# A change to a kernel

A Trainium2 kernel in Tile. Each change is traced through the code before it is run; then its result is given, and at the end why.

## The inputs

From the reference program:

~~~python
D_MODEL = 1024
BATCH = 1
SEQ = 512
DEPTH = 2
CHUNK = 64
N_MIXERS = 2
GLA_HEADS = 4
GLA_DK = D_MODEL // 2
GLA_DV = D_MODEL
GLA_DK_HEAD = GLA_DK // GLA_HEADS
GLA_DV_HEAD = GLA_DV // GLA_HEADS
GLA_GATE_RANK = 16
GLA_GATE_TAU = 16.0
GLA_IN_WIDTH = 2 * GLA_DK + 2 * GLA_DV + GLA_GATE_RANK
ATT_HEADS = 16
ATT_HEAD_DIM = D_MODEL // ATT_HEADS
LEFT_CHUNKS = 8
BAND = (LEFT_CHUNKS + 1) * CHUNK
MAX_REL = 128
N_REL = 2 * MAX_REL + 1
D_FF = 4 * D_MODEL
DEEPNORM_ALPHA = (2.0 * DEPTH) ** 0.25
DEEPNORM_BETA = (8.0 * DEPTH) ** -0.25
LN_EPS = 1e-5
RMS_EPS = 1e-6
NEG_INF = -1e30
N_GLA_LAYERS = (DEPTH + 1) // 2
N_ATT_LAYERS = DEPTH // 2
kernel_name = "hybrid_gla_chunkattn_deepnorm_adaln"
_drawn_inputs = setup_inputs
def setup_inputs(seed: int = 0) -> dict:
    key = jax.random.key(seed)
    ks = jax.random.split(key, 16)
    nrm = lambda k, shape, s: jax.random.normal(k, shape, jnp.float32) * s
    D = D_MODEL
    return {
        "x": nrm(ks[0], (BATCH, SEQ, D), 1.0),
        "c": nrm(ks[1], (BATCH, D), 1.0),
        "w_ada": nrm(ks[2], (DEPTH, D, 6 * D), 0.1 * D ** -0.5),
        "b_ada": nrm(ks[3], (DEPTH, 6 * D), 0.02),
        "ln_g": 1.0 + nrm(ks[4], (DEPTH, 2, D), 0.02),
        "ln_b": nrm(ks[5], (DEPTH, 2, D), 0.02),
        "gla_w_in": nrm(ks[6], (N_GLA_LAYERS, D, GLA_IN_WIDTH), D ** -0.5),
        "gla_w_gk2": nrm(ks[7], (N_GLA_LAYERS, GLA_GATE_RANK, GLA_DK), GLA_GATE_RANK ** -0.5),
        "gla_b_gk": nrm(ks[8], (N_GLA_LAYERS, GLA_DK), 0.1),
        "gla_g_norm": 1.0 + nrm(ks[9], (N_GLA_LAYERS, GLA_HEADS, GLA_DV_HEAD), 0.02),
        "gla_w_out": nrm(ks[10], (N_GLA_LAYERS, GLA_DV, D), DEEPNORM_BETA * GLA_DV ** -0.5),
        "att_w_in": nrm(ks[11], (N_ATT_LAYERS, D, 3 * D), D ** -0.5),
        "att_b_in": nrm(ks[12], (N_ATT_LAYERS, 3 * D), 0.02),
        "att_rel_bias": nrm(ks[13], (N_ATT_LAYERS, ATT_HEADS, N_REL), 0.2),
        "att_w_out": nrm(ks[14], (N_ATT_LAYERS, D, D), DEEPNORM_BETA * D ** -0.5),
        "ff_w1": nrm(jax.random.fold_in(ks[15], 0), (DEPTH, D, D_FF), D ** -0.5),
        "ff_w2": nrm(jax.random.fold_in(ks[15], 1), (DEPTH, D_FF, D), DEEPNORM_BETA * D_FF ** -0.5),
    }
def setup_inputs(seed=0):
    import zlib
    import numpy as np
    out = dict(_drawn_inputs(seed))
    spreads = {}
    factors = {'gla_b_gk': 6.713, 'gla_g_norm': 8.0, 'att_b_in': 7.867, 'att_rel_bias': 7.52}
    for name, (base, spread) in spreads.items():
        noise = np.random.default_rng([zlib.crc32(name.encode()), seed]).standard_normal(out[name].shape)
        drawn = base * np.exp(spread * noise) if base else spread * noise
        out[name] = __import__('jax').numpy.asarray(drawn.astype(out[name].dtype))
    for name, factor in factors.items():
        out[name] = (out[name] * factor).astype(out[name].dtype)
    return out
~~~

## The kernel

This version passes the check below. Parts that the changes do not touch are left out, as marked.

~~~python
from contextlib import ExitStack
import concourse.bass as bass
import concourse.tile as tile
import concourse.bass_isa as bass_isa
from concourse import mybir
from concourse.masks import make_identity
from concourse._compat import with_exitstack
F32 = mybir.dt.float32
F32R = mybir.dt.float32r
U32 = mybir.dt.uint32
AF = mybir.ActivationFunctionType
ALU = mybir.AluOpType
AX = mybir.AxisListType
P = 128
D = 1024
S = 512
KT = D // P
HT = S // 2
ALPHA = 4.0 ** 0.25
LN_EPS = 1e-5
RMS_EPS = 1e-6
NEG = -1e30
TAU = 16.0
C_ADA = 0
C_LNG = 96
C_LNB = 128
C_BGK = 160
C_GN = 164
C_BQ = 172
C_BK = 180
N_COL = 188
SH1, SC1, G1, SH2, SC2, G2 = range(6)
@with_exitstack
def trunk(ctx, tc, xT, c, ada, cols, gk1, gk2, w_qk, w_v, w_g, w_go, a_qk, a_v, a_bv, a_tab,
          a_win, a_o, f1, f2, out):
    nc = tc.nc
    V, A, G, T = nc.vector, nc.scalar, nc.gpsimd, nc.tensor
    const = ctx.enter_context(tc.tile_pool(name="const", bufs=1))
    xpool = ctx.enter_context(tc.tile_pool(name="xpool", bufs=1))
    act = ctx.enter_context(tc.tile_pool(name="act", bufs=26))
    rawp = ctx.enter_context(tc.tile_pool(name="rawp", bufs=5))
    wp = ctx.enter_context(tc.tile_pool(name="wp", bufs=4))
    psp = ctx.enter_context(tc.tile_pool(name="psp", bufs=8, space=bass.MemoryType.PSUM))
    uid = [0]
    def nm(s):
        uid[0] += 1
        return f"{s}{uid[0]}"
    def bank():
        return psp.tile([P, S], F32, tag="ps", name=nm("ps"))
    def act_r():
        return act.tile([P, 2, S], F32R, tag="act", name=nm("ar"))
    def act_f():
        return act.tile([P, 2, S], F32, tag="act", name=nm("af"))
    def tt(eng, o, a, b, op):
        eng.tensor_tensor(out=o, in0=a, in1=b, op=op)
    def stt(o, a, s, b, op0, op1):
        V.scalar_tensor_tensor(out=o, in0=a, scalar=s, in1=b, op0=op0, op1=op1)
    def lo_of(eng, o, x, hi):
        eng.tensor_tensor(out=o, in0=x, in1=hi.bitcast(F32), op=ALU.subtract)
    def mm3(ps, lhs, rhs, start, stop):
        T.matmul(ps, lhs[0], rhs[0], start=start, stop=False)
        T.matmul(ps, lhs[0], rhs[1], start=False, stop=False)
        T.matmul(ps, lhs[1], rhs[0], start=False, stop=stop)
    def tab_ln():
        A.preload_act_table_set("natural_log_exp_and_others")
    col = const.tile([P, N_COL], F32, name="col")
    csil = act.tile([P, D], F32, tag="act", name="csil")
    nc.sync.dma_start(out=csil, in_=c.to_broadcast([P, D]))
    nc.sync.dma_start(out=col, in_=cols)
    A.activation(out=csil, in_=csil, func=AF.Silu)
    tab_ln()
    xs = [xpool.tile([P, S], F32, name=f"x{k}") for k in range(KT)]
    mods = const.tile([P, 2, 48], F32, name="mods")
    eps_rms = const.tile([P, 1], F32, name="eps_rms")
    ident = const.tile([P, P], F32, name="ident")
    ones_c = const.tile([P, P], F32, name="ones_c")
    ones_h = const.tile([P, P], F32, name="ones_h")
    for l in range(2):
        for t in (SC1, G1, SC2, G2):
            b = C_ADA + l * 48 + t * 8
            G.tensor_scalar(out=col[:, b:b + 8], in0=col[:, b:b + 8], scalar1=1.0, scalar2=None, op0=ALU.add)
    def ada_unit(l, t, k):
        raw = rawp.tile([P, D], F32, tag="raw", name=nm("raw"))
        nc.sync.dma_start(out=raw, in_=ada[l, t * 8 + k])
        i = t * 8 + k
        V.scalar_tensor_tensor(out=raw, in0=raw, scalar=1.0, in1=csil, op0=ALU.mult, op1=ALU.mult,
                               accum_out=mods[:, l, i:i + 1])
        tt(V, mods[:, l, i:i + 1], mods[:, l, i:i + 1], col[:, C_ADA + l * 48 + i:C_ADA + l * 48 + i + 1], ALU.add)
    def mod(l, t, k):
        return mods[:, l, t * 8 + k:t * 8 + k + 1]
    plan = []
    state = {"pos": 0, "look": 0}
    ready_w, ready_f = [], []
    def emit_unit():
        kind, what = plan[state["pos"]]
# ... lines 96 to 99 left out
        raw = rawp.tile([P, D], F32, tag="raw", name=nm("raw"))
        nc.sync.dma_start(out=raw, in_=what)
        if kind == "f":
            hi = act.tile([P, D], F32R, tag="act", name=nm("fhi"))
            lo = act.tile([P, D], F32R, tag="act", name=nm("flo"))
        else:
            hi = wp.tile([P, D], F32R, tag="whi", name=nm("whi"))
            lo = wp.tile([P, D], F32R, tag="wlo", name=nm("wlo"))
        A.copy(out=hi, in_=raw)
        lo_of(G if kind == "p" else V, lo, raw, hi)
        (ready_f if kind == "f" else ready_w).append((hi, lo))
    def fill(n=None):
        n = state["look"] if n is None else n
        while len(ready_w) < n and state["pos"] < len(plan):
            emit_unit()
    def next_w(f=True):
        fill(1)
        r = ready_w.pop(0)
        if f:
            fill()
        return r
    def add_units(units, adas=(), per=1, kind="w"):
        adas = list(adas)
        for u in units:
            plan.append((kind, u))
            for _ in range(per):
                if adas:
                    plan.append(("a", adas.pop(0)))
        for a in adas:
            plan.append(("a", a))
    def add_out(units, fgs, adas=()):
        adas = list(adas)
        for i, u in enumerate(units):
# ... lines 133 to 136 left out
            if adas and i < 4:
                plan.append(("a", adas.pop(0)))
        for a in adas:
            plan.append(("a", a))
    def ada_list(l, *ts):
        return [(l, t, k) for t in ts for k in range(8)]
    for k in range(KT):
        plan.append(("a", (0, SH1, k)))
        plan.append(("a", (0, SC1, k)))
        plan.append(("p", w_qk[k]))
    add_units([w_v[k] for k in range(8)], ada_list(0, G1))
    add_units([w_g[k] for k in range(8)], ada_list(0, SC2), kind="p")
    fg1 = lambda l: [f1[l, m] for m in range(4)]
    plan += [("a", x) for x in ada_list(0, SH2)]
    add_out([w_go[k] for k in range(8)], fg1(0))
    def add_mlp(l, fgs, ad):
        ad = list(ad)
        add_units([f1[l, m] for m in range(4, 8)], ad[:8], 2)
        rest = [u for g in range(3) for u in [f2[l, g * 8 + m] for m in range(8)] + [f1[l, g * 8 + 8 + m] for m in range(8)]]
        add_units(rest, ad[8:])
        add_out([f2[l, 24 + m] for m in range(8)], fgs)
# ... lines 158 to 162 left out
    add_mlp(1, [], [])
    def wk(w, k, n=P):
        return w[0][:, k * n:(k + 1) * n], w[1][:, k * n:(k + 1) * n]
    def uk(u, k, lo=0, hi=S):
        return u[k][:, 0, lo:hi], u[k][:, 1, lo:hi]
    def mtile(u):
        w = next_w()
        ps = bank()
        for k in range(KT):
            mm3(ps, wk(w, k), uk(u, k), k == 0, k == KT - 1)
        return ps
    def ln_cols(l, i, nxt):
        r = {}
        g = col[:, C_LNG + (l * 2 + i) * 8:C_LNG + (l * 2 + i) * 8 + 8]
        b = col[:, C_LNB + (l * 2 + i) * 8:C_LNB + (l * 2 + i) * 8 + 8]
        r["g"], r["b"] = g, b
        if nxt is not None:
            nl, sh, sc = nxt
            mS = mods[:, nl, sc * 8:sc * 8 + 8]
            mH = mods[:, nl, sh * 8:sh * 8 + 8]
            a1 = const.tile([P, 8], F32, name=nm("a1"))
            b1 = const.tile([P, 8], F32, name=nm("b1"))
            tt(G, a1, g, mS, ALU.mult)
            tt(G, b1, b, mS, ALU.mult)
            tt(G, b1, b1, mH, ALU.add)
            ag = const.tile([P, 8], F32, name=nm("ag"))
            ab = const.tile([P, 8], F32, name=nm("ab"))
            G.tensor_scalar(out=ag, in0=g, scalar1=ALPHA, scalar2=None, op0=ALU.mult)
            G.tensor_scalar(out=ab, in0=b, scalar1=ALPHA, scalar2=None, op0=ALU.mult)
            r.update(a=a1, b1=b1, ag=ag, ab=ab)
        return r
    cur = {}
    def boundary(src, l, gt, open_lnt, mk_cols, fg_evac, events=None, final=False):
        acc = act_f()
        accz, accq = acc[:, 0, :], acc[:, 1, :]
        shs = act_f()
        shift = shs[:, 0, :]
        nsq = [0]
        def sq_of(x, n):
            q = shs[:, 1, 0:n]
            if n < S:
                nsq[0] += 1
                q = shs[:, 1, (nsq[0] % 2) * HT:(nsq[0] % 2 + 1) * HT]
            A.activation(out=q, in_=x, func=AF.Square)
            return q
        pss, wts, left = {}, {}, {}
        def part(m, ks):
            if m not in pss:
                wts[m] = next_w()
                pss[m] = bank()
                left[m] = KT
            for k in ks:
                mm3(pss[m], wk(wts[m], k), uk(src, k), left[m] == KT, left[m] == 1)
                left[m] -= 1
        def ev(m):
            stt(xs[m], pss[m], mod(l, gt, m), xs[m], ALU.mult, ALU.add)
            if m == 1:
                tt(V, accz, xs[0], xs[1], ALU.add)
        def shift_mm():
            pm = bank()
            T.matmul(pm, ones_h, accz, start=True, stop=True)
            A.copy(out=shift, in_=pm)
            for j in (4, 5, 6, 7, 0, 1):
                tt(G, xs[j], xs[j], shift, ALU.subtract)
        for e in (events or [(0, range(8)), (1, range(8)), (2, range(8)), (3, range(8))]):
            if callable(e):
                e()
                continue
            part(*e)
            m = e[0]
            if left[m] == 0:
                if m == 2:
                    shift_mm()
                ev(m)
        lnt = open_lnt()
        lnc = mk_cols()
        ws = [next_w(False) for _ in range(4)]
        for m in (2, 3):
            tt(V, xs[m], xs[m], shift, ALU.subtract)
        tt(V, accz, xs[0], xs[1], ALU.add)
        A.activation(out=accq, in_=xs[0], func=AF.Square)
        tt(G, accq, accq, sq_of(xs[1], S), ALU.add)
        for m in (2, 3):
            tt(V, accz, accz, xs[m], ALU.add)
            tt(G, accq, accq, sq_of(xs[m], S), ALU.add)
        def half_mm(m, hf, ps, j):
            o = ps[:, j * HT:(j + 1) * HT]
            for k in range(KT):
                mm3(o, wk(ws[m - 4], k), uk(src, k, hf * HT, (hf + 1) * HT), k == 0, k == KT - 1)
        def half_ev(m, hf, ps, j):
            hs = slice(hf * HT, (hf + 1) * HT)
            xh = xs[m][:, hs]
            stt(xh, ps[:, j * HT:(j + 1) * HT], mod(l, gt, m), xh, ALU.mult, ALU.add)
            q = sq_of(xh, HT)
            tt(V, accz[:, hs], accz[:, hs], xh, ALU.add)
            tt(V if m == 7 else G, accq[:, hs], accq[:, hs], q, ALU.add)
        st = {}
        def tl(tag, bufs=2):
            return lnt.tile([P, HT], F32, tag=tag, bufs=bufs, name=nm(tag))
        def stats1(hf):
            h0 = hf * HT
            ps = bank()
            dm = ps[:, 0:HT]
            qm = ps[:, HT:S]
            T.matmul(dm, ones_c, accz[:, h0:h0 + HT], start=True, stop=True)
            T.matmul(qm, ones_c, accq[:, h0:h0 + HT], start=True, stop=True)
            d2 = tl("d2")
            A.activation(out=d2, in_=dm, func=AF.Square)
            ve = tl("ve", 1)
            stt(ve, qm, LN_EPS, d2, ALU.add, ALU.subtract)
            ln = tl("d2")
            A.activation(out=ln, in_=ve, func=AF.Ln)
            y0 = tl("y0", 1)
            A.activation(out=y0, in_=ln, func=AF.Exp, scale=-0.5)
            st[hf] = dm, ve, y0
        def stats2(hf):
            dm, ve, y0 = st[hf]
            t = tl("d2")
            tt(V, t, y0, y0, ALU.mult)
            stt(t, t, -0.5, ve, ALU.mult, ALU.mult)
            y = tl("y")
            stt(y, t, 1.5, y0, ALU.add, ALU.mult)
            nmr = tl("nmr")
            stt(nmr, dm, -1.0, y, ALU.mult, ALU.mult)
            st[hf] = y, nmr
        un = None if final else [act_r() for _ in range(KT)]
        def apply(hf, ks):
            hs = slice(hf * HT, (hf + 1) * HT)
            y, nmr = st[hf]
            for k in ks:
                xh = xs[k][:, hs]
                odd = k % 2 == 1
                tt(G if odd else V, xh, xh, y, ALU.mult)
                tt(G if odd and final else V, xh, xh, nmr, ALU.add)
                if final:
                    o = tl("u", 4)
                    A.activation(out=o, in_=xh, func=AF.Identity, scale=lnc["g"][:, k:k + 1], bias=lnc["b"][:, k:k + 1])
                    nc.sync.dma_start(out=out[k * P:(k + 1) * P, hs], in_=o)
                else:
                    a1, b1 = lnc["a"][:, k:k + 1], lnc["b1"][:, k:k + 1]
                    u = tl("u", 4)
                    V.tensor_scalar(out=u, in0=xh, scalar1=a1, scalar2=b1, op0=ALU.mult, op1=ALU.add)
                    A.activation(out=un[k][:, 0, hs], in_=xh, func=AF.Identity, scale=a1, bias=b1)
                    lo_of(V, un[k][:, 1, hs], u, un[k][:, 0, hs])
        pa = [bank(), bank()]
        for m in range(4, 8):
            half_mm(m, 0, pa[(m - 4) // 2], m % 2)
            if m % 2:
                half_ev(m - 1, 0, pa[(m - 4) // 2], 0)
                half_ev(m, 0, pa[(m - 4) // 2], 1)
        pb = [bank(), bank()]
        half_mm(4, 1, pb[0], 0)
        stats1(0)
        stats2(0)
        half_mm(5, 1, pb[0], 1)
        apply(0, (0, 1))
        half_ev(4, 1, pb[0], 0)
        half_ev(5, 1, pb[0], 1)
        half_mm(6, 1, pb[1], 0)
        half_mm(7, 1, pb[1], 1)
        apply(0, (2, 3))
        if final:
            apply(0, (4, 5, 6, 7))
            half_ev(6, 1, pb[1], 0)
            half_ev(7, 1, pb[1], 1)
            stats1(1)
            stats2(1)
            apply(1, range(8))
            return None
        half_ev(6, 1, pb[1], 0)
        half_ev(7, 1, pb[1], 1)
        fw = [ready_f.pop(0) for _ in range(4)]
        def fg(hf, pf, ks):
            for k in ks:
                for i in range(4):
                    mm3(pf[i // 2][:, (i % 2) * HT:(i % 2 + 1) * HT], wk(fw[i], k), uk(un, k, hf * HT, (hf + 1) * HT),
                        k == 0 and i % 2 == 0, k == KT - 1 and i % 2 == 1)
        fa = [bank(), bank()]
        fg(0, fa, (0, 1))
        stats1(1)
# ... lines 343 to 350 left out
        for hf, pf in ((0, fa), (1, fb)):
# ... lines 352 to 356 left out
    def gla():
        es = ExitStack()
        gc = es.enter_context(tc.tile_pool(name="gc", bufs=1))
        gt = es.enter_context(tc.tile_pool(name="gt", bufs=2))
        gk2_sb = gc.tile([48, S], F32, name="gk2_sb")
        gk_raw = gc.tile([P, KT, 16], F32, name="gk_raw")
        gk_sb = gc.tile([48, S], F32, name="gk_sb")
        rmask = gc.tile([P, S], F32, name="rmask")
        sel = gc.tile([P, S], F32, name="sel")
        at = [gc.tile([P, S], F32, name=f"at{i}") for i in range(2)]
        u = [act_r() for _ in range(KT)]
        pss = [bank() for _ in range(8)]
        for k in range(KT):
            nc.sync.dma_start(out=xs[k], in_=xT[k * P:(k + 1) * P, :])
            w = next_w()
            A.activation(out=u[k][:, 0, :], in_=xs[k], func=AF.Identity, scale=mod(0, SC1, k), bias=mod(0, SH1, k))
            uf = gt.tile([P, S], F32, tag="t1", name=nm("uf"))
            V.tensor_scalar(out=uf, in0=xs[k], scalar1=mod(0, SC1, k), scalar2=mod(0, SH1, k), op0=ALU.mult, op1=ALU.add)
            lo_of(V, u[k][:, 1, :], uf, u[k][:, 0, :])
            for m in range(8):
                mm3(pss[m], wk(w, m), uk(u, k), k == 0, k == KT - 1)
            if k == 1:
                G.memset(gk2_sb, 0.0)
                nc.sync.dma_start(out=gk2_sb[0:16, :], in_=gk2)
                nc.sync.dma_start(out=gk2_sb[32:48, :], in_=gk2)
                nc.sync.dma_start(out=gk_raw, in_=gk1)
                gk_t = wp.tile([P, D], F32R, tag="whi", name="gk_w")
                G.memset(gk_t.bitcast(F32), 0.0)
# ... lines 385 to 403 left out
        for h in range(4):
            A.activation(out=qk[h][:, 0, :], in_=pss[h], func=AF.Copy, scale=float(P) ** -0.5)
            V.tensor_copy(qk[h][:, 1, :], pss[4 + h])
        pg = bank()
        for k in range(KT):
            for i in range(2):
                T.matmul(pg, gk_w[:, k, :], u[k][:, i, :], start=(k == 0 and i == 0), stop=(k == KT - 1 and i == 1))
        A.copy(out=gk_sb, in_=pg[0:48, :])
        for k in range(KT):
            G.tensor_scalar(out=xs[k], in0=xs[k], scalar1=ALPHA, scalar2=None, op0=ALU.mult)
        v = [act_f() for _ in range(4)]
        vf = [t.rearrange("p a b -> p (a b)") for t in v]
        qf, q2, dec = {}, {}, {}
        def prep(h):
            pz = bank()
            T.matmul(pz, gk2_sb[:, h * P:(h + 1) * P], gk_sb, start=True, stop=True)
            bcol = col[:, C_BGK + h:C_BGK + h + 1]
            e = gt.tile([P, S], F32, tag="t1", name=nm("e"))
            A.activation(out=e, in_=pz, func=AF.Abs, bias=bcol)
            L = gt.tile([P, S], F32, tag="t2", name=nm("L"))
            V.tensor_scalar(out=L, in0=pz, scalar1=bcol, scalar2=0.0, op0=ALU.add, op1=ALU.min)
            A.activation(out=e, in_=e, func=AF.Exp, scale=-1.0)
            A.activation(out=e, in_=e, func=AF.Ln, bias=1.0)
            tt(V, L, L, e, ALU.subtract)
            cum = gt.tile([P, 4, P], F32, tag="t3", name=nm("cum"))
            cumf = cum.rearrange("p b t -> p (b t)")
            V.tensor_tensor_scan(out=cumf, data0=rmask, data1=L, initial=0.0, op0=ALU.mult, op1=ALU.add)
            M = gt.tile([P, 4, P], F32, tag="t2", name=nm("M"))
            Mf = M.rearrange("p b t -> p (b t)")
            tt(V, M, cum, cum[:, :, 63:64].to_broadcast([P, 4, P]), ALU.subtract)
            dd = gc.tile([P, 3], F32, name=nm("dec"))
            tt(V, dd, M[:, 0:3, 127:128].rearrange("p a b -> p (a b)"),
               cum[:, 1:4, 63:64].rearrange("p a b -> p (a b)"), ALU.add)
            e1 = gt.tile([P, S], F32, tag="t1", name=nm("e1"))
            e2 = gt.tile([P, S], F32, tag="t3", name=nm("e2"))
# ... lines 439 to 448 left out
        kts, rss, pos_, sgs, sqs = {}, {}, {}, {}, {}
        def s1(h):
            f, b = qf[h], q2[h]
            pf, pb, pt = bank(), bank(), bank()
            for j in range(4):
                js = slice(j * P, (j + 1) * P)
                T.matmul(pf[:, js], f[:, 1, js], f[:, 0, js], start=True, stop=True)
            for j in range(4):
                js = slice(j * P, (j + 1) * P)
                T.matmul(pb[:, js], b[:, 1, js], b[:, 0, js], start=True, stop=True)
            for j in range(3):
                js = slice(j * P, (j + 1) * P)
                T.transpose(out=pt[:, js], in_=f[:, 1, js], identity=ident)
            a = at[h % 2]
            a3 = a.rearrange("p (b t) -> p b t", t=P)
            pf3 = pf.rearrange("p (b t) -> p b t", t=P)
            A.copy(out=a[0:64, :], in_=pf[0:64, :])
            A.copy(out=a3[64:128, :, 64:128], in_=pf3[64:128, :, 64:128])
            kt = gt.tile([P, 3 * P], F32, tag="kt", bufs=2, name=nm("kt"))
            A.copy(out=kt, in_=pt[:, 0:3 * P])
            V.copy_predicated(a, sel.bitcast(U32), pb)
            kts[h] = kt
        def s2(h):
            pu = [bank(), bank()]
            ra = act_f().rearrange("p a b -> p (a b)")
            rs = []
            for j in range(3):
                o = pu[j // 2][:, (j % 2) * 256:(j % 2) * 256 + 256]
                T.matmul(o, kts[h][:, j * P:(j + 1) * P], vf[j][:, h * 256:(h + 1) * 256], start=True, stop=True)
            for j in range(3):
                o = pu[j // 2][:, (j % 2) * 256:(j % 2) * 256 + 256]
                r = ra[:, j * 256:(j + 1) * 256]
                if j == 0:
                    V.tensor_scalar(out=r, in0=o, scalar1=dec[h][:, 0:1], scalar2=None, op0=ALU.mult)
                else:
                    tt(V, r, o, rs[-1], ALU.add)
                    V.tensor_scalar(out=r, in0=r, scalar1=dec[h][:, j:j + 1], scalar2=None, op0=ALU.mult)
                rs.append(r)
            rss[h] = rs
        def s3(h):
            f, a, rs, sg = qf[h], at[h % 2], rss[h], sgs[h]
            sq = []
            for d in range(2):
                ps = bank()
                for j in range(4):
                    js = slice(j * P, (j + 1) * P)
                    c0 = h * 256 + d * P
                    T.matmul(ps[:, js], vf[j][:, c0:c0 + P], a[:, js], start=True, stop=(j == 0))
                    if j:
                        T.matmul(ps[:, js], rs[j - 1][:, d * P:(d + 1) * P], f[:, 0, js], start=False, stop=True)
                s = gt.tile([P, S], F32, tag="t1", name=nm("s"))
                A.activation(out=s, in_=ps, func=AF.Square)
                stt(sg[:, d, :], ps, col[:, C_GN + h * 2 + d:C_GN + h * 2 + d + 1], sg[:, d, :], ALU.mult, ALU.mult)
                sq.append(s)
            sqa = gt.tile([P, S], F32, tag="t3", name=nm("sqa"))
            tt(V, sqa, sq[0], sq[1], ALU.add)
            sqs[h] = sqa
        o = []
        def s4(h):
            pm = bank()
            T.matmul(pm, ones_h, sqs[h], start=True, stop=True)
            y0 = gt.tile([P, S], F32, tag="t3", name=nm("y0"))
            A.activation(out=y0, in_=pm, func=AF.Ln, bias=eps_rms)
            A.activation(out=y0, in_=y0, func=AF.Exp, scale=-0.5)
            ve = gt.tile([P, S], F32, tag="t2", name=nm("ve"))
            V.tensor_scalar(out=ve, in0=pm, scalar1=RMS_EPS, scalar2=None, op0=ALU.add)
            t = gt.tile([P, S], F32, tag="t1", name=nm("t"))
            tt(V, t, y0, y0, ALU.mult)
            stt(t, t, -0.5, ve, ALU.mult, ALU.mult)
            stt(y0, t, 1.5, y0, ALU.add, ALU.mult)
            for d in range(2):
                r = act_r()
                tt(V, sgs[h][:, d, :], sgs[h][:, d, :], y0, ALU.mult)
                A.copy(out=r[:, 0, :], in_=sgs[h][:, d, :])
                lo_of(V, r[:, 1, :], sgs[h][:, d, :], r[:, 0, :])
                o.append(r)
        def gproj(m):
            if m % 2 == 0:
                sgs[m // 2] = act_f()
            ps = mtile(u)
            A.activation(out=sgs[m // 2][:, m % 2, :], in_=ps, func=AF.Silu)
        def vpass(n, hooks):
            pv = [bank() for _ in range(4)]
            for j in range(4):
                w = next_w()
                for kk in range(2):
                    k = 2 * j + kk
                    for i in range(4):
                        mm3(pv[i], uk(u, k, i * P, (i + 1) * P), wk(w, kk, S), k == 0, k == KT - 1)
                hooks[j]()
            for i in range(4):
                if i % 2:
                    V.tensor_copy(v[i][:, n, :], pv[i])
                else:
                    A.copy(out=v[i][:, n, :], in_=pv[i])
        nop = lambda: None
        vpass(0, [lambda h=h: prep(h) for h in range(4)])
# ... lines 546 to 553 left out
        gproj(3)
        s3(1)
        s1(3)
        tab_ln()
        s4(0)
        gproj(4)
        s2(3)
# ... lines 561 to 563 left out
        gproj(6)
        gproj(7)
        s3(3)
        tab_ln()
        s4(2)
        ev = [(0, range(6)), lambda: s4(3), (1, range(6)), (2, range(6)), (0, (6, 7)), (1, (6, 7)), (2, (6, 7)), (3, range(8))]
        return o, ev, es
    qs, ks = [None] * 8, [None] * 8
    bq8 = const.tile([P, 8], F32, name="bq8")
    def evac_qk(p, is_k, ps, h0, h1):
        lst = ks if is_k else qs
        if lst[p] is None:
            lst[p] = act_r()
        t = lst[p]
        f = cur["tmp"].tile([P, S], F32, tag="h32", bufs=2, name=nm("f"))
        if is_k:
            b, sc = col[:, C_BK + p:C_BK + p + 1], 1.0
        else:
            b, sc = bq8[:, p:p + 1], 0.125
        A.activation(out=f[:, h0:h1], in_=ps, func=AF.Identity, scale=sc, bias=b)
        A.copy(out=t[:, 0, h0:h1], in_=f[:, h0:h1])
        lo_of(V, t[:, 1, h0:h1], f[:, h0:h1], t[:, 0, h0:h1])
    def att(u):
        es = ExitStack()
        ac = es.enter_context(tc.tile_pool(name="ac", bufs=1))
        ab_ = es.enter_context(tc.tile_pool(name="ab", bufs=2))
        cur["tmp"] = ab_
        vt = [ac.tile([P, 8, 192], F32, name=f"vt{i}") for i in range(4)]
        for i in range(4):
            G.memset(vt[i][:, :, 64:128], 1.0)
        tab_c = ac.tile([P, 16], F32, name="tab_c")
        nc.sync.dma_start(out=tab_c, in_=a_tab.to_broadcast([P, 16]))
        def load_bias(h, t):
            nc.sync.dma_start(out=t, in_=a_win[h])
            G.tensor_scalar(out=t, in0=t, scalar1=tab_c[:, h:h + 1], scalar2=None, op0=ALU.subtract)
            G.memset(t[64:128, 0:64], NEG)
        W = [S, 384, 256, P]
        st, mbs, sps = {}, {}, {}
        def s_mm(h):
            p, r0 = h // 2, (h % 2) * 64
            rows = slice(r0, r0 + 64)
            q, k = qs[p], ks[p]
            pss = []
            for j in range(4):
                ps = bank()
                n = max(W[j], 256)
                mm3(ps[:, 0:n], (k[rows, 0, j * P:(j + 1) * P], k[rows, 1, j * P:(j + 1) * P]),
                    (q[rows, 0, S - n:S], q[rows, 1, S - n:S]), True, True)
                pss.append(ps)
            sps[h] = pss
        def s_a(h):
            sA, sB = act_f(), act_f()
            b = sB[:, 0, 256:S]
            load_bias(h, b)
            sAf = sA.rearrange("p a b -> p (a b)")
            s = [sAf[:, 0:S], sAf[:, S:S + 384], sB[:, 0, 0:256], sAf[:, S + 384:2 * S]]
            for j in range(4):
                ps = sps[h][j]
                off = max(W[j], 256) - W[j]
                nb = min(W[j], 256)
                tt(V, s[j][:, 0:nb], ps[:, off:off + nb], b[:, 0:nb], ALU.add)
                if W[j] > 256:
                    A.copy(out=s[j][:, 256:W[j]], in_=ps[:, 256:W[j]])
            mx = sB[:, 1, :]
            A.copy(out=mx[:, 0:P], in_=s[0][:, 0:P])
            tt(V, mx[:, P:S], s[0][:, P:S], s[1], ALU.max)
            tt(V, mx[:, 256:S], mx[:, 256:S], s[2], ALU.max)
            tt(V, mx[:, 384:S], mx[:, 384:S], s[3], ALU.max)
            mb = ab_.tile([P, S], F32, tag="mb", name=nm("mb"))
            G.partition_all_reduce(mb, mx, P, bass_isa.ReduceOp.max)
            tt(G, s[0], s[0], mb, ALU.subtract)
            st[h] = (s, sAf)
            mbs[h] = mb
        def s_b(h):
            s, sAf = st[h]
            mb = mbs[h]
            tt(V, s[1], s[1], mb[:, P:S], ALU.subtract)
            tt(V, s[2], s[2], mb[:, 256:S], ALU.subtract)
            tt(V, s[3], s[3], mb[:, 384:S], ALU.subtract)
            A.activation(out=sAf, in_=sAf, func=AF.Exp)
            A.activation(out=s[2], in_=s[2], func=AF.Exp)
        def pv(h):
            p = h // 2
            c0 = (h % 2) * 64
            ps = bank()
            s = st[h][0]
            for j in range(4):
                T.matmul(ps[:, j * P:S], vt[j][:, p, c0:c0 + P], s[j], start=(j == 0), stop=(j == 3))
            return ps
        o = []
        def finish(p, pa, pb):
            s = ab_.tile([P, S], F32, tag="h32", name=nm("s"))
            A.copy(out=s[0:64, :], in_=pa[64:128, :])
            A.copy(out=s[64:128, :], in_=pb[0:64, :])
            y = ab_.tile([P, S], F32, tag="mb", name=nm("y"))
            A.activation(out=y, in_=s, func=AF.Ln)
            A.activation(out=y, in_=y, func=AF.Exp, scale=-1.0)
            tt(V, s, s, y, ALU.mult)
            V.tensor_scalar(out=s, in0=s, scalar1=-1.0, scalar2=2.0, op0=ALU.mult, op1=ALU.add)
            tt(V, y, y, s, ALU.mult)
            tt(V, s[0:64, :], pa[0:64, :], y[0:64, :], ALU.mult)
            tt(V, s[64:128, :], pb[64:128, :], y[64:128, :], ALU.mult)
            r = act_r()
            A.copy(out=r[:, 0, :], in_=s)
            lo_of(V, r[:, 1, :], s, r[:, 0, :])
            o.append(r)
        bv = act_f()
        nc.sync.dma_start(out=bv.rearrange("p a b -> p (a b)"), in_=a_bv.to_broadcast([P, D]))
        def vpass(n, hooks):
            pvb = [bank() for _ in range(4)]
            for j in range(4):
                w = next_w()
                for kk in range(2):
                    k = 2 * j + kk
                    for i in range(4):
                        mm3(pvb[i], uk(u, k, i * P, (i + 1) * P), wk(w, kk, S), k == 0, k == KT - 1)
                hooks[j]()
            for i in range(4):
                ov = vt[i][:, n * 4:(n + 1) * 4, :].rearrange("p a (b c) -> p a b c", c=64)[:, :, 0:3:2, :]
                tt(V, ov, pvb[i].rearrange("p (a b c) -> p a b c", b=2, c=64),
                   bv[:, n, :].rearrange("p (a b c) -> p a b c", b=2, c=64), ALU.add)
        def both(*fs):
            def f():
                for x in fs:
                    x()
            return f
        nop = lambda: None
        vpass(0, [nop, nop, lambda: s_mm(0), lambda: s_a(0)])
        vpass(1, [lambda: s_mm(1), both(lambda: s_b(0), lambda: s_a(1)), nop, lambda: s_b(1)])
        for p in range(6):
            pq = mtile(u)
            s_mm(2 * p + 2)
            evac_qk(p + 2, 0, pq, 0, S)
            s_a(2 * p + 2)
            pk = mtile(u)
            s_mm(2 * p + 3)
            evac_qk(p + 2, 1, pk, 0, S)
            s_b(2 * p + 2)
            s_a(2 * p + 3)
            pa = pv(2 * p)
            pb = pv(2 * p + 1)
            finish(p, pa, pb)
            s_b(2 * p + 3)
        hold = {}
        def e_s(h):
            return both(lambda: s_mm(h), lambda: s_a(h))
        def e_pv(h):
            def f():
                hold[h] = pv(h)
            return f
        ev = [e_s(14), (0, range(5)), both(lambda: s_mm(15), lambda: s_b(14), lambda: s_a(15)), e_pv(12), e_pv(13),
              lambda: finish(6, hold[12], hold[13]), lambda: s_b(15), (1, range(6)), (0, (5, 6)), (2, range(6)),
# ... lines 716 to 718 left out
    def mlp_fns():
        hs = []
        def evac_h(i, ps, h0, h1):
            if i == len(hs):
                hs.append(act_r())
            h = hs[i]
            f = cur["tmp"].tile([P, S], F32, tag="h32", bufs=2, name=nm("h32"))
            r = cur["tmp"].tile([P, S], F32, tag="r32", bufs=2, name=nm("r32"))
            A.activation(out=r[:, h0:h1], in_=ps, func=AF.Relu)
            tt(V, f[:, h0:h1], r[:, h0:h1], r[:, h0:h1], ALU.mult)
            A.copy(out=h[:, 0, h0:h1], in_=f[:, h0:h1])
            lo_of(V, h[:, 1, h0:h1], f[:, h0:h1], h[:, 0, h0:h1])
        def run(u, l):
            for g in range(4):
                for m in range(8):
                    if g or m >= 4:
                        evac_h(g * 8 + m, mtile(u), 0, S)
                cur = hs[g * 8:g * 8 + 8]
                if g < 3:
                    for m in range(8):
                        ps = mtile(cur)
                        stt(xs[m], ps, mod(l, G2, m), xs[m], ALU.mult, ALU.add)
            return hs[24:]
        return evac_h, run
    def opener(es, n):
        def f():
            if es is not None:
                es.close()
            e = ExitStack()
            cur["es"] = e
            cur["tmp"] = e.enter_context(tc.tile_pool(name=f"lnt{n}", bufs=1))
            return cur["tmp"]
        return f
    def same():
        return cur["tmp"]
    G.tensor_scalar(out=bq8, in0=col[:, C_BQ:C_BQ + 8], scalar1=0.125, scalar2=None, op0=ALU.mult)
    o, ev, es = gla()
    evac_h, run = mlp_fns()
    u = boundary(o, 0, G1, opener(es, 0), lambda: ln_cols(0, 0, (0, SH2, SC2)), evac_h, ev)
    hs = run(u, 0)
    u = boundary(hs, 0, G2, same, lambda: ln_cols(0, 1, (1, SH1, SC1)),
                 lambda i, ps, h0, h1: evac_qk(i // 2, i % 2, ps, h0, h1))
    cur["es"].close()
    o, ev, es = att(u)
    evac_h, run = mlp_fns()
    u = boundary(o, 1, G1, opener(es, 1), lambda: ln_cols(1, 0, (1, SH2, SC2)), evac_h, ev)
    hs = run(u, 1)
    boundary(hs, 1, G2, same, lambda: ln_cols(1, 1, None), None, final=True)
    cur["es"].close()
def kernel(**inputs):
# ... lines 769 to 773 left out
    def mt(w):
        k, m = w.shape
        return w.reshape(k // (8 * P), 8, P, m // P, P).transpose(0, 3, 2, 1, 4).reshape(-1, P, 8 * P)
    def half(w):
        return w.reshape(4, 2, P, 2, S).transpose(3, 0, 2, 1, 4).reshape(8, P, 2 * S)
# ... lines 779 to 781 left out
    tab = a["att_rel_bias"][0]
# ... lines 783 to 806 left out
    args = [nc.dram_tensor(k, v.shape, mybir.dt.from_np(v.dtype), kind="ExternalInput").ap() for k, v in d.items()]
    args.append(nc.dram_tensor("out", (D, S), F32, kind="ExternalOutput").ap())
# ... lines 809 to 813 left out
~~~

## The check

Each version is built for the chip and then run in the instruction-level simulator with its race detector on. The run must end, and the outputs must be finite and agree with the reference within bounds. A version can fail by a data race, a semaphore race, a deadlock, NaN or inf, wrong values, a read of memory that it has not written, or a refusal by the build. The simulator fills memory that was never written with NaN and refuses most reads of bytes that still belong to an earlier tile. Tile gives a tile its slot at its first write; tiles of one tag take their slots in the order in which the code first writes them, while other ready work may be reordered; a deadlock over slots is found when the kernel is built. The race detector takes semaphore waits and drains, with what follows from them, as order. Queue order serves between TensorE's matmuls and transposes, except in the row-tile case below; on another engine it does not order a compute instruction's write after an earlier compute instruction's read, whatever the distance. It also counts as data races, when nothing orders them, two engines on one PSUM bank and 32-partition quadrant, reads included; two matmuls from different row tiles of one tiling mode into one bank and quadrant; and two Pool instructions in which different Q7 cores both read or both write the same 16 partitions, the cores being counted from each operand's start partition. A wait on an engine's compute instruction covers its earlier compute instructions. Most reads of SBUF or PSUM bytes last written under another tensor's name are refused, padding included.

## Change 1, to the kernel above

~~~diff
--- before.py
+++ after.py
@@ -56,32 +56,39 @@
     def stt(o, a, s, b, op0, op1):
         V.scalar_tensor_tensor(out=o, in0=a, scalar=s, in1=b, op0=op0, op1=op1)
     def lo_of(eng, o, x, hi):
-        eng.tensor_tensor(out=o, in0=x, in1=hi.bitcast(F32), op=ALU.subtract)
+        return eng.tensor_tensor(out=o, in0=x, in1=hi.bitcast(F32), op=ALU.subtract)
     def mm3(ps, lhs, rhs, start, stop):
         T.matmul(ps, lhs[0], rhs[0], start=start, stop=False)
         T.matmul(ps, lhs[0], rhs[1], start=False, stop=False)
         T.matmul(ps, lhs[1], rhs[0], start=False, stop=stop)
-    def tab_ln():
-        A.preload_act_table_set("natural_log_exp_and_others")
+    last = {}
+    def tab_ln(after):
+        with tc.issue_after(after.ins):
+            last["tab"] = A.preload_act_table_set("natural_log_exp_and_others")
+    def after_tab(f):
+        with tc.issue_after(last["tab"].ins):
+            return f()
     col = const.tile([P, N_COL], F32, name="col")
     csil = act.tile([P, D], F32, tag="act", name="csil")
     nc.sync.dma_start(out=csil, in_=c.to_broadcast([P, D]))
-    nc.sync.dma_start(out=col, in_=cols)
-    A.activation(out=csil, in_=csil, func=AF.Silu)
-    tab_ln()
+    tab_ln(A.activation(out=csil, in_=csil, func=AF.Silu))
     xs = [xpool.tile([P, S], F32, name=f"x{k}") for k in range(KT)]
     mods = const.tile([P, 2, 48], F32, name="mods")
     eps_rms = const.tile([P, 1], F32, name="eps_rms")
     ident = const.tile([P, P], F32, name="ident")
     ones_c = const.tile([P, P], F32, name="ones_c")
     ones_h = const.tile([P, P], F32, name="ones_h")
-    for l in range(2):
-        for t in (SC1, G1, SC2, G2):
-            b = C_ADA + l * 48 + t * 8
-            G.tensor_scalar(out=col[:, b:b + 8], in0=col[:, b:b + 8], scalar1=1.0, scalar2=None, op0=ALU.add)
     def ada_unit(l, t, k):
         raw = rawp.tile([P, D], F32, tag="raw", name=nm("raw"))
         nc.sync.dma_start(out=raw, in_=ada[l, t * 8 + k])
+        if (l, t, k) == (0, SH1, 0):
+            nc.sync.dma_start(out=col, in_=cols)
+            for ll in range(2):
+                for ty in (SC1, G1, SC2, G2):
+                    b = C_ADA + ll * 48 + ty * 8
+                    G.tensor_scalar(out=col[:, b:b + 8], in0=col[:, b:b + 8], scalar1=1.0, scalar2=None, op0=ALU.add)
+        if t == SC1 and l == 0:
+            nc.sync.dma_start(out=xs[k], in_=xT[k * P:(k + 1) * P, :])
         i = t * 8 + k
         V.scalar_tensor_tensor(out=raw, in0=raw, scalar=1.0, in1=csil, op0=ALU.mult, op1=ALU.mult,
                                accum_out=mods[:, l, i:i + 1])
@@ -105,8 +112,12 @@
         else:
             hi = wp.tile([P, D], F32R, tag="whi", name=nm("whi"))
             lo = wp.tile([P, D], F32R, tag="wlo", name=nm("wlo"))
-        A.copy(out=hi, in_=raw)
-        lo_of(G if kind == "p" else V, lo, raw, hi)
+        if kind == "s":
+            for q in range(2):
+                A.copy(out=hi[:, q * S:(q + 1) * S], in_=raw[:, q * S:(q + 1) * S])
+        else:
+            A.copy(out=hi, in_=raw)
+        last["lo"] = lo_of(G if kind in "ps" else V, lo, raw, hi)
         (ready_f if kind == "f" else ready_w).append((hi, lo))
     def fill(n=None):
         n = state["look"] if n is None else n
@@ -143,7 +154,7 @@
     for k in range(KT):
         plan.append(("a", (0, SH1, k)))
         plan.append(("a", (0, SC1, k)))
-        plan.append(("p", w_qk[k]))
+        plan.append(("s", w_qk[k]))
     add_units([w_v[k] for k in range(8)], ada_list(0, G1))
     add_units([w_g[k] for k in range(8)], ada_list(0, SC2), kind="p")
     fg1 = lambda l: [f1[l, m] for m in range(4)]
@@ -165,8 +176,8 @@
         return w[0][:, k * n:(k + 1) * n], w[1][:, k * n:(k + 1) * n]
     def uk(u, k, lo=0, hi=S):
         return u[k][:, 0, lo:hi], u[k][:, 1, lo:hi]
-    def mtile(u):
-        w = next_w()
+    def mtile(u, f=True):
+        w = next_w(f)
         ps = bank()
         for k in range(KT):
             mm3(ps, wk(w, k), uk(u, k), k == 0, k == KT - 1)
@@ -222,8 +233,10 @@
             pm = bank()
             T.matmul(pm, ones_h, accz, start=True, stop=True)
             A.copy(out=shift, in_=pm)
-            for j in (4, 5, 6, 7, 0, 1):
+            for j in (4, 5, 6, 7):
                 tt(G, xs[j], xs[j], shift, ALU.subtract)
+            for j in (0, 1):
+                tt(V, xs[j], xs[j], shift, ALU.subtract)
         for e in (events or [(0, range(8)), (1, range(8)), (2, range(8)), (3, range(8))]):
             if callable(e):
                 e()
@@ -231,7 +244,7 @@
             part(*e)
             m = e[0]
             if left[m] == 0:
-                if m == 2:
+                if m == 3:
                     shift_mm()
                 ev(m)
         lnt = open_lnt()
@@ -255,7 +268,7 @@
             stt(xh, ps[:, j * HT:(j + 1) * HT], mod(l, gt, m), xh, ALU.mult, ALU.add)
             q = sq_of(xh, HT)
             tt(V, accz[:, hs], accz[:, hs], xh, ALU.add)
-            tt(V if m == 7 else G, accq[:, hs], accq[:, hs], q, ALU.add)
+            tt(V if m == 7 or (final and hf and m > 5) else G, accq[:, hs], accq[:, hs], q, ALU.add)
         st = {}
         def tl(tag, bufs=2):
             return lnt.tile([P, HT], F32, tag=tag, bufs=bufs, name=nm(tag))
@@ -291,7 +304,7 @@
             y, nmr = st[hf]
             for k in ks:
                 xh = xs[k][:, hs]
-                odd = k % 2 == 1
+                odd = (k % 2 == 1) if not (final and hf) else k in (1, 4, 6)
                 tt(G if odd else V, xh, xh, y, ALU.mult)
                 tt(G if odd and final else V, xh, xh, nmr, ALU.add)
                 if final:
@@ -304,33 +317,32 @@
                     V.tensor_scalar(out=u, in0=xh, scalar1=a1, scalar2=b1, op0=ALU.mult, op1=ALU.add)
                     A.activation(out=un[k][:, 0, hs], in_=xh, func=AF.Identity, scale=a1, bias=b1)
                     lo_of(V, un[k][:, 1, hs], u, un[k][:, 0, hs])
-        pa = [bank(), bank()]
+        pa = {}
         for m in range(4, 8):
-            half_mm(m, 0, pa[(m - 4) // 2], m % 2)
-            if m % 2:
-                half_ev(m - 1, 0, pa[(m - 4) // 2], 0)
-                half_ev(m, 0, pa[(m - 4) // 2], 1)
-        pb = [bank(), bank()]
-        half_mm(4, 1, pb[0], 0)
+            pa[m] = bank()
+            half_mm(m, 0, pa[m], 0)
+            half_ev(m, 0, pa[m], 0)
+        pb = {m: bank() for m in range(4, 8)}
+        half_mm(4, 1, pb[4], 0)
         stats1(0)
         stats2(0)
-        half_mm(5, 1, pb[0], 1)
+        half_mm(5, 1, pb[5], 0)
         apply(0, (0, 1))
-        half_ev(4, 1, pb[0], 0)
-        half_ev(5, 1, pb[0], 1)
-        half_mm(6, 1, pb[1], 0)
-        half_mm(7, 1, pb[1], 1)
-        apply(0, (2, 3))
+        half_ev(4, 1, pb[4], 0)
+        half_mm(6, 1, pb[6], 0)
+        apply(0, (2,))
+        half_ev(5, 1, pb[5], 0)
+        half_mm(7, 1, pb[7], 0)
+        apply(0, (3,))
         if final:
             apply(0, (4, 5, 6, 7))
-            half_ev(6, 1, pb[1], 0)
-            half_ev(7, 1, pb[1], 1)
+        half_ev(6, 1, pb[6], 0)
+        half_ev(7, 1, pb[7], 0)
+        if final:
             stats1(1)
             stats2(1)
             apply(1, range(8))
             return None
-        half_ev(6, 1, pb[1], 0)
-        half_ev(7, 1, pb[1], 1)
         fw = [ready_f.pop(0) for _ in range(4)]
         def fg(hf, pf, ks):
             for k in ks:
@@ -367,14 +379,17 @@
         u = [act_r() for _ in range(KT)]
         pss = [bank() for _ in range(8)]
         for k in range(KT):
-            nc.sync.dma_start(out=xs[k], in_=xT[k * P:(k + 1) * P, :])
             w = next_w()
             A.activation(out=u[k][:, 0, :], in_=xs[k], func=AF.Identity, scale=mod(0, SC1, k), bias=mod(0, SH1, k))
             uf = gt.tile([P, S], F32, tag="t1", name=nm("uf"))
             V.tensor_scalar(out=uf, in0=xs[k], scalar1=mod(0, SC1, k), scalar2=mod(0, SH1, k), op0=ALU.mult, op1=ALU.add)
             lo_of(V, u[k][:, 1, :], uf, u[k][:, 0, :])
             for m in range(8):
-                mm3(pss[m], wk(w, m), uk(u, k), k == 0, k == KT - 1)
+                T.matmul(pss[m], wk(w, m)[0], uk(u, k)[0], start=(k == 0), stop=False)
+            for m in range(8):
+                T.matmul(pss[m], wk(w, m)[0], uk(u, k)[1], start=False, stop=False)
+            for m in range(8):
+                T.matmul(pss[m], wk(w, m)[1], uk(u, k)[0], start=False, stop=(k == KT - 1))
             if k == 1:
                 G.memset(gk2_sb, 0.0)
                 nc.sync.dma_start(out=gk2_sb[0:16, :], in_=gk2)
@@ -409,8 +424,9 @@
             for i in range(2):
                 T.matmul(pg, gk_w[:, k, :], u[k][:, i, :], start=(k == 0 and i == 0), stop=(k == KT - 1 and i == 1))
         A.copy(out=gk_sb, in_=pg[0:48, :])
-        for k in range(KT):
-            G.tensor_scalar(out=xs[k], in0=xs[k], scalar1=ALPHA, scalar2=None, op0=ALU.mult)
+        with tc.issue_after(last["lo"].ins):
+            for k in range(KT):
+                G.tensor_scalar(out=xs[k], in0=xs[k], scalar1=ALPHA, scalar2=None, op0=ALU.mult)
         v = [act_f() for _ in range(4)]
         vf = [t.rearrange("p a b -> p (a b)") for t in v]
         qf, q2, dec = {}, {}, {}
@@ -422,7 +438,7 @@
             A.activation(out=e, in_=pz, func=AF.Abs, bias=bcol)
             L = gt.tile([P, S], F32, tag="t2", name=nm("L"))
             V.tensor_scalar(out=L, in0=pz, scalar1=bcol, scalar2=0.0, op0=ALU.add, op1=ALU.min)
-            A.activation(out=e, in_=e, func=AF.Exp, scale=-1.0)
+            after_tab(lambda: A.activation(out=e, in_=e, func=AF.Exp, scale=-1.0))
             A.activation(out=e, in_=e, func=AF.Ln, bias=1.0)
             tt(V, L, L, e, ALU.subtract)
             cum = gt.tile([P, 4, P], F32, tag="t3", name=nm("cum"))
@@ -508,7 +524,7 @@
             pm = bank()
             T.matmul(pm, ones_h, sqs[h], start=True, stop=True)
             y0 = gt.tile([P, S], F32, tag="t3", name=nm("y0"))
-            A.activation(out=y0, in_=pm, func=AF.Ln, bias=eps_rms)
+            after_tab(lambda: A.activation(out=y0, in_=pm, func=AF.Ln, bias=eps_rms))
             A.activation(out=y0, in_=y0, func=AF.Exp, scale=-0.5)
             ve = gt.tile([P, S], F32, tag="t2", name=nm("ve"))
             V.tensor_scalar(out=ve, in0=pm, scalar1=RMS_EPS, scalar2=None, op0=ALU.add)
@@ -526,7 +542,7 @@
             if m % 2 == 0:
                 sgs[m // 2] = act_f()
             ps = mtile(u)
-            A.activation(out=sgs[m // 2][:, m % 2, :], in_=ps, func=AF.Silu)
+            last["silu"] = A.activation(out=sgs[m // 2][:, m % 2, :], in_=ps, func=AF.Silu)
         def vpass(n, hooks):
             pv = [bank() for _ in range(4)]
             for j in range(4):
@@ -554,7 +570,7 @@
         gproj(3)
         s3(1)
         s1(3)
-        tab_ln()
+        tab_ln(last["silu"])
         s4(0)
         gproj(4)
         s2(3)
@@ -564,7 +580,7 @@
         gproj(6)
         gproj(7)
         s3(3)
-        tab_ln()
+        tab_ln(last["silu"])
         s4(2)
         ev = [(0, range(6)), lambda: s4(3), (1, range(6)), (2, range(6)), (0, (6, 7)), (1, (6, 7)), (2, (6, 7)), (3, range(8))]
         return o, ev, es
@@ -593,39 +609,43 @@
             G.memset(vt[i][:, :, 64:128], 1.0)
         tab_c = ac.tile([P, 16], F32, name="tab_c")
         nc.sync.dma_start(out=tab_c, in_=a_tab.to_broadcast([P, 16]))
-        def load_bias(h, t):
-            nc.sync.dma_start(out=t, in_=a_win[h])
-            G.tensor_scalar(out=t, in0=t, scalar1=tab_c[:, h:h + 1], scalar2=None, op0=ALU.subtract)
-            G.memset(t[64:128, 0:64], NEG)
+        ng = ac.tile([P, 16], F32, name="ng")
+        G.tensor_scalar(out=ng, in0=tab_c, scalar1=-1.0, scalar2=None, op0=ALU.mult)
+        sab = {}
+        def s_pre(h):
+            sA, sB = act_f(), act_f()
+            b = sB[:, 0, 256:S]
+            nc.sync.dma_start(out=b, in_=a_win[h])
+            G.memset(b[64:128, 0:64], NEG)
+            sab[h] = sA, sB, b
         W = [S, 384, 256, P]
         st, mbs, sps = {}, {}, {}
         def s_mm(h):
             p, r0 = h // 2, (h % 2) * 64
             rows = slice(r0, r0 + 64)
             q, k = qs[p], ks[p]
-            pss = []
+            pss = [bank()[:, 0:S], bank()[:, 0:384]]
+            pl = bank()
+            pss += [pl[:, 0:256], pl[:, 256:S]]
             for j in range(4):
-                ps = bank()
+                ps = pss[j]
                 n = max(W[j], 256)
                 mm3(ps[:, 0:n], (k[rows, 0, j * P:(j + 1) * P], k[rows, 1, j * P:(j + 1) * P]),
                     (q[rows, 0, S - n:S], q[rows, 1, S - n:S]), True, True)
-                pss.append(ps)
             sps[h] = pss
         def s_a(h):
-            sA, sB = act_f(), act_f()
-            b = sB[:, 0, 256:S]
-            load_bias(h, b)
+            sA, sB, b = sab[h]
             sAf = sA.rearrange("p a b -> p (a b)")
             s = [sAf[:, 0:S], sAf[:, S:S + 384], sB[:, 0, 0:256], sAf[:, S + 384:2 * S]]
             for j in range(4):
                 ps = sps[h][j]
                 off = max(W[j], 256) - W[j]
                 nb = min(W[j], 256)
-                tt(V, s[j][:, 0:nb], ps[:, off:off + nb], b[:, 0:nb], ALU.add)
+                stt(s[j][:, 0:nb], ps[:, off:off + nb], ng[:, h:h + 1], b[:, 0:nb], ALU.add, ALU.add)
                 if W[j] > 256:
                     A.copy(out=s[j][:, 256:W[j]], in_=ps[:, 256:W[j]])
             mx = sB[:, 1, :]
-            A.copy(out=mx[:, 0:P], in_=s[0][:, 0:P])
+            V.tensor_copy(mx[:, 0:P], s[0][:, 0:P])
             tt(V, mx[:, P:S], s[0][:, P:S], s[1], ALU.max)
             tt(V, mx[:, 256:S], mx[:, 256:S], s[2], ALU.max)
             tt(V, mx[:, 384:S], mx[:, 384:S], s[3], ALU.max)
@@ -651,22 +671,32 @@
                 T.matmul(ps[:, j * P:S], vt[j][:, p, c0:c0 + P], s[j], start=(j == 0), stop=(j == 3))
             return ps
         o = []
-        def finish(p, pa, pb):
+        fin = {}
+        def fin1(p, pa, pb):
             s = ab_.tile([P, S], F32, tag="h32", name=nm("s"))
             A.copy(out=s[0:64, :], in_=pa[64:128, :])
             A.copy(out=s[64:128, :], in_=pb[0:64, :])
             y = ab_.tile([P, S], F32, tag="mb", name=nm("y"))
             A.activation(out=y, in_=s, func=AF.Ln)
             A.activation(out=y, in_=y, func=AF.Exp, scale=-1.0)
+            fin[p] = s, y, pa, pb
+        def fin2(p):
+            s, y, pa, pb = fin[p]
             tt(V, s, s, y, ALU.mult)
             V.tensor_scalar(out=s, in0=s, scalar1=-1.0, scalar2=2.0, op0=ALU.mult, op1=ALU.add)
             tt(V, y, y, s, ALU.mult)
             tt(V, s[0:64, :], pa[0:64, :], y[0:64, :], ALU.mult)
             tt(V, s[64:128, :], pb[64:128, :], y[64:128, :], ALU.mult)
+        def fin3(p):
+            s = fin[p][0]
             r = act_r()
             A.copy(out=r[:, 0, :], in_=s)
             lo_of(V, r[:, 1, :], s, r[:, 0, :])
             o.append(r)
+        def finish(p, pa, pb):
+            fin1(p, pa, pb)
+            fin2(p)
+            fin3(p)
         bv = act_f()
         nc.sync.dma_start(out=bv.rearrange("p a b -> p (a b)"), in_=a_bv.to_broadcast([P, D]))
         def vpass(n, hooks):
@@ -688,22 +718,37 @@
                     x()
             return f
         nop = lambda: None
+        s_pre(0)
+        s_pre(1)
         vpass(0, [nop, nop, lambda: s_mm(0), lambda: s_a(0)])
-        vpass(1, [lambda: s_mm(1), both(lambda: s_b(0), lambda: s_a(1)), nop, lambda: s_b(1)])
+        vpass(1, [lambda: s_mm(1), both(lambda: s_b(0), lambda: s_a(1)), nop, nop])
+        prev = None
         for p in range(6):
-            pq = mtile(u)
+            pq = mtile(u, False)
+            s_pre(2 * p + 2)
+            s_pre(2 * p + 3)
+            if prev:
+                fin1(*prev)
+                fin2(p - 1)
+                fin3(p - 1)
+            s_b(2 * p + 1)
             s_mm(2 * p + 2)
             evac_qk(p + 2, 0, pq, 0, S)
             s_a(2 * p + 2)
-            pk = mtile(u)
+            fill(2)
+            pk = mtile(u, False)
             s_mm(2 * p + 3)
             evac_qk(p + 2, 1, pk, 0, S)
+            s_a(2 * p + 3)
             s_b(2 * p + 2)
-            s_a(2 * p + 3)
-            pa = pv(2 * p)
-            pb = pv(2 * p + 1)
-            finish(p, pa, pb)
-            s_b(2 * p + 3)
+            fill(2)
+            prev = (p, pv(2 * p), pv(2 * p + 1))
+        fin1(*prev)
+        fin2(5)
+        fin3(5)
+        s_b(11 + 2)
+        s_pre(14)
+        s_pre(15)
         hold = {}
         def e_s(h):
             return both(lambda: s_mm(h), lambda: s_a(h))
~~~

### Trace

1. Hunks, in order.
 - Helpers: `lo_of` returns its instruction; `tab_ln(after)`, `last` and `after_tab` add order edges on ScalarE.
 - Head: `nc.sync.dma_start(out=col, in_=cols)` and the eight `+1` ops on `col` leave the head and go into `ada_unit`, guarded by `(l, t, k) == (0, SH1, 0)`. The `xs[k]` loads go there too, under `t == SC1 and l == 0`.
 - `emit_unit`: new kind "s", two half copies into `whi`, `wlo` made on Pool.
 - `mtile(u, f)`: optional fill.
 - `boundary`: shift matmul at m == 3; xs[0], xs[1] shifted on VectorE; one bank per half tile (`pa`, `pb`); final-pass engine choices.
 - `gla`: matmuls regrouped by operand; `issue_after` around the ALPHA scaling; table-order edges.
 - `att`: `ng` [P,16]; `s_pre` loads the bias early; heads' scores in three banks instead of four; `fin1/2/3`; head order shifted.

2. Edges. `tab_ln(A.activation(...))` sets `last["tab"]` before any `after_tab` runs, since it runs at the head. `last["lo"]` is set by the first emitted weight unit, before the ALPHA loop. An edge points from a later instruction to an earlier one on the same engine, and if the last `lo_of` was on VectorE the Pool scalings get none. No cycle follows.

3. `xs` loads. Does gla read `xs[k]` before the load? The plan holds `("a",(0,SH1,k))`, `("a",(0,SC1,k))`, `("s", w_qk[k])`. For k = 0, `next_w` calls `fill(1)`, which emits units until one weight is ready, so both "a" units of k = 0 precede the pop. The same holds at k = 4 and k = 7. Each `xs[k]` is loaded once, and its first reader, `A.activation(out=u[k][:, 0, :], in_=xs[k]...)`, follows that `next_w`. Closed.

4. `col` load. Who reads `col`, and is each reader coded after the moved DMA? Within `ada_unit`, the `tt(V, mods..., col[...])` stands after it. `prep`, `s3`, `ln_cols` and `evac_qk` run later than the first unit. One reader remains at the bottom of `trunk`, outside every hunk:
 `G.tensor_scalar(out=bq8, in0=col[:, C_BQ:C_BQ + 8], scalar1=0.125, ...)`
 followed by `o, ev, es = gla()`.

5. Does any unit get emitted before that line? `ada_unit` is called from the plan through `emit_unit` (partly left out). `emit_unit` is called by `fill`, and `fill` by `next_w` and by direct calls. Above the bottom section the printed trunk-level lines only append to `plan` (`add_units`, `add_out`, `add_mlp`, `plan.append`). The unprinted lines 158 to 162 sit between `add_mlp`'s definition and `add_mlp(1, [], [])`, among plan building. The first printed `next_w()` is in `gla`'s k = 0 trip. So in traced order the `bq8` op reads columns 172 to 179 of `col` before the DMA that writes `col`. Before the change, the head DMA preceded it.

6. Can Tile's tracking reverse this? It records dependences from code order. A read followed by a write is a write-after-read, so the DMA would be held behind the `bq8` op rather than the other way round. `col` is a `bufs=1` tile with no write at that time, and a slot comes only at a first write. The read therefore meets either a tile without a slot or bytes never written, which hold NaN. Nothing supplies C_BQ values. `bq8` is also not recomputed: `const.tile([P, 8], F32, name="bq8")` has that one writer, and `evac_qk` uses it as the bias for q. This finding stands.

7. Remaining places: scores. `pl` holds j = 2 in columns 0:256 and j = 3 in 256:512. Each is a complete mm3 group (start True, stop True), issued in turn. The second start clears only bits, not data, as the Trainium skill's PSUM page states, so the finished j = 2 sums survive. For j = 3, off = 128, giving `ps[:,128:256]`, inside its 256 columns. The `stt` takes one PSUM tensor, one SBUF tensor and an SBUF pointer scalar; the PSUM page allows at most one PSUM tensor input. `ng` is written by Pool from `tab_c` after its DMA. Closed.

8. Slots of "mb" (2). s_a(0) takes one, s_b(0) frees it, and s_a(1) takes one. In trip p = 0, s_b(1) frees it; s_a(2) and s_a(3) take two; s_b(2) frees one. In trip 1, fin1's `y` takes that one, fin2 ends it, s_b(3) frees the other, then s_a(4), s_a(5). At the end, `y` of fin1(5) uses the slot s_b(12) freed, and s_b(13) follows. At most two are live. Closed.

9. "act" slots (26) at p = 5, just before sA(13): u 8, q/k of pairs 6 and 7 4, heads 10 and 11 4, sB and sA of heads 12 and 13 4, o 5, csil 1 if still live. That is 26, including the tile being taken. After pv(10), pv(11) four go back and u is free. It fits on the printed lines; f units emitted by `fill(2)` depend on left-out plan lines.

10. PSUM: in `att` trip p, when s_mm(2p+3) starts, pk and three new banks are live; pq, prev and the earlier scores have coded readers before it. In `boundary`, pa[m] is evacuated before pb needs its banks. `pa` and `pb` tiles are each evacuated by a `half_ev` coded soon after, and `stats1` needs one bank. Eight suffice.

11. `boundary` shift: at m == 3, accz is xs[0]+xs[1] from `ev(1)`, already done in gla's event order; xs[2], xs[3] are shifted later, as before. The arithmetic is unchanged. Closed.

12. Weighing. The read of `col` in step 5 comes ahead of the load on every schedule, since the write-after-read between these two keeps their code order. The slot count in step 9 is tight but only possible. The forecast is a read of bytes nobody has written: `bq8` from `col` ahead of its only load. The builder might meet it first as a tile without a slot, but the cause is the same unwritten read.

Verdict before the run: it reads memory that it has not written, or goes out of bounds (chance of passing: 4 in 100).

### Result

The version read memory that it had not written, or went out of bounds.

~~~text
RuntimeError: Attempt to read data for sbuf tensor col_73 (id: 6) accessed memory that's uninitialized
~~~

## Trying a fix

Steps 4 to 6 of the trace found this fault. `col_73` in the message is the tile `col`; the uninitialized read is the `bq8` op on columns 172 to 179, coded before `gla()` first emits the moved DMA. The repair must code that op after the load; directly after `gla()` suffices, since `evac_qk` uses `bq8` only later.

~~~diff
--- before.py
+++ after.py
@@ -797,6 +797,6 @@
     def same():
         return cur["tmp"]
+    o, ev, es = gla()
     G.tensor_scalar(out=bq8, in0=col[:, C_BQ:C_BQ + 8], scalar1=0.125, scalar2=None, op0=ALU.mult)
-    o, ev, es = gla()
     evac_h, run = mlp_fns()
     u = boundary(o, 0, G1, opener(es, 0), lambda: ln_cols(0, 0, (0, SH2, SC2)), evac_h, ev)
~~~

The first `next_w()` in `gla()` emits the unit that loads `col`, so the `bq8` op becomes a read after that write, and Tile orders it. Its columns lie outside the eight `+1` ranges, and the first use of `bq8` is in the second `boundary`. No tile or byte is added. What remains is a fault hidden so far; the 26 "act" slots around the early `s_pre` calls are tight, with left-out plan lines bearing on them, but a deadlock over slots would have been found when the kernel was built. Chance of passing: 77 in 100.

The patched version passed the check.

The run confirms that coding the `bq8` op after `gla()` ends the uninitialized read, and that the "act" slots suffice for this build; the patched version was not run on a chip. The patch cures the fault and keeps every part of the change. It gives up only the early place of one small Pool op in code order. No other printed reader of `col` is coded ahead of the load. The run tested all hunks together, so none is proven alone.

## Why change 1 failed

Tile records dependences in code order, so a load coded after a read can only wait behind that read and never supply it. Before the change, the head DMA stood before the `bq8` line and protected it, although no hunk touches that line.

A chip would be harmed too (not run): the code makes `bq8` from whatever bytes lie there, and `evac_qk` adds it to q as bias.

The trace in hindsight. The forecast was right, and by the real cause: steps 4 and 5 decided it, finding the reader outside every hunk and the first unit inside `gla`.

Step 5 rested partly on left-out lines 158 to 162 and `emit_unit`, and said so. The patched version, which changes only the order of the `bq8` line and the call of `gla`, bears the reading out. Step 9 is false in its count. Just before sA(13) is taken, u and pair 6 have had their last reads, since `pk = mtile(u, False)` and `s_mm(13)` are coded before `s_a(13)`, which writes sA(13) first. The printed tiles of the loop peak at the first write of sA(12), in `s_a(12)`: u 8, pair 6 2, q of pair 7 1, heads 10 and 11 4, sB(12), sB(13) and sA(12) 3, o 5 and csil 1 if still live, which is 24 and not 26. When k of pair 7 is written, u and pair 6 have had their last reads. The try repeats that count when it calls the 26 slots tight. The f units stay uncounted, because their plan lines are left out; only the runs show that the slots suffice.

To carry over. When a load is moved from straight-line setup into a helper that runs on demand, list every reader of the tile, those outside the diff included, and check that each is coded after the call of the helper that issues the load.
